# A change to a kernel

A Trainium2 kernel in Tile. Each change is traced through the code before it is run; then its result is given, and at the end why.

## The inputs

From the reference program:

~~~python
D_MODEL = 1024
BATCH = 1
SEQ = 2048
DEPTH = 2
N_EVEN = (DEPTH + 1) // 2
N_ODD = DEPTH // 2
NORM_EPS = 1e-6
RG_WIDTH = D_MODEL
RG_HEADS = 8
RG_HEAD_DIM = RG_WIDTH // RG_HEADS
RG_CONV = 4
RG_C = 8.0
RG_CONV_LEFT = 2
SC_WIDTH = D_MODEL
SC_CONV = 3
SC_CONV_LEFT = 1
EVEN_IN = 2 * RG_WIDTH + 4 * SC_WIDTH
EVEN_MIX = RG_WIDTH + SC_WIDTH
GLA_HEADS = 4
GLA_KEY = D_MODEL // 2
GLA_VAL = D_MODEL
GLA_DK = GLA_KEY // GLA_HEADS
GLA_DV = GLA_VAL // GLA_HEADS
GLA_RANK = 16
GLA_NORMALIZER = 16.0
GLA_CHUNK = 64
ODD_IN = 2 * GLA_KEY + 2 * GLA_VAL + 2 * GLA_RANK
kernel_name = 'hybrid_rglru_shortconv_gla_encoder'
_drawn_inputs = setup_inputs
def setup_inputs(seed: int = 0) -> dict:
    key = jax.random.key(seed)
    ks = jax.random.split(key, 20)
    nrm = jax.random.normal
    f32 = jnp.float32
    lam_a = jax.random.uniform(ks[8], (N_EVEN, 2, RG_WIDTH), f32, minval=0.9, maxval=0.999)
    lam_s = lam_a ** (1.0 / RG_C)
    rg_lambda = jnp.log(lam_s) - jnp.log1p(-lam_s)
    return {
        'x': nrm(ks[0], (BATCH, SEQ, D_MODEL), f32),
        'even_norm_pre': 1.0 + 0.05 * nrm(ks[1], (N_EVEN, D_MODEL), f32),
        'even_norm_post': 1.0 + 0.05 * nrm(ks[2], (N_EVEN, D_MODEL), f32),
        'even_w_in': nrm(ks[3], (N_EVEN, D_MODEL, EVEN_IN), f32) * D_MODEL ** -0.5,
        'rg_conv_w': nrm(ks[4], (N_EVEN, RG_CONV, RG_WIDTH), f32) * RG_CONV ** -0.5,
        'rg_conv_b': 0.01 * nrm(ks[5], (N_EVEN, RG_WIDTH), f32),
        'rg_gate_w': nrm(ks[6], (N_EVEN, 2, 2, RG_HEADS, RG_HEAD_DIM, RG_HEAD_DIM), f32) * RG_HEAD_DIM ** -0.5,
        'rg_gate_b': 0.01 * nrm(ks[7], (N_EVEN, 2, 2, RG_HEADS, RG_HEAD_DIM), f32),
        'rg_lambda': rg_lambda,
        'sc_conv_w': nrm(ks[9], (N_EVEN, SC_CONV, SC_WIDTH), f32) * SC_CONV ** -0.5,
        'even_w_out': nrm(ks[10], (N_EVEN, EVEN_MIX, D_MODEL), f32) * EVEN_MIX ** -0.5,
        'odd_norm_pre': 1.0 + 0.05 * nrm(ks[11], (N_ODD, D_MODEL), f32),
        'odd_norm_post': 1.0 + 0.05 * nrm(ks[12], (N_ODD, D_MODEL), f32),
        'odd_w_in': nrm(ks[13], (N_ODD, D_MODEL, ODD_IN), f32) * D_MODEL ** -0.5,
        'gla_w_gate_lr': nrm(ks[14], (N_ODD, 2, GLA_RANK, GLA_KEY), f32) * GLA_RANK ** -0.5,
        'gla_b_gate': 1.0 + 0.3 * nrm(ks[15], (N_ODD, 2, GLA_KEY), f32),
        'gla_norm_g': 1.0 + 0.05 * nrm(ks[16], (N_ODD, GLA_DV), f32),
        'odd_w_out': nrm(ks[17], (N_ODD, GLA_VAL, D_MODEL), f32) * GLA_VAL ** -0.5,
    }
def setup_inputs(seed=0):
    import zlib
    import numpy as np
    out = dict(_drawn_inputs(seed))
    spreads = {}
    factors = {'rg_gate_b': 8.0}
    for name, (base, spread) in spreads.items():
        noise = np.random.default_rng([zlib.crc32(name.encode()), seed]).standard_normal(out[name].shape)
        drawn = base * np.exp(spread * noise) if base else spread * noise
        out[name] = __import__('jax').numpy.asarray(drawn.astype(out[name].dtype))
    for name, factor in factors.items():
        out[name] = (out[name] * factor).astype(out[name].dtype)
    return out
~~~

## The kernel

This version passes the check below. Parts that the changes do not touch are left out, as marked.

~~~python
from contextlib import ExitStack
import concourse.bass as bass
import concourse.tile as tile
from concourse import mybir
from concourse._compat import with_exitstack
F32 = mybir.dt.float32
F16 = mybir.dt.float16
F32R = mybir.dt.float32r
I32 = mybir.dt.int32
U8 = mybir.dt.uint8
AF = mybir.ActivationFunctionType
ALU = mybir.AluOpType
# ... lines 13 to 16 left out
NCH = 4
CH = 512
# ... lines 19 to 21 left out
EPS = 1e-6
C_GPRE, C_GPOST, C_CW, C_CB, C_GB, C_LAM, C_SW = 0, 8, 16, 48, 56, 88, 104
C_OPRE, C_OPOST, C_BG, C_HG, NPAR = 128, 136, 144, 152, 154
SETS = {
    0: ("exp_and_others", {AF.Exp, AF.Tanh}),
    2: ("sigmoid_and_others", {AF.Sigmoid, AF.Tanh}),
    3: ("sqrt_and_others", {AF.Sqrt}),
    6: ("natural_log_exp_and_others", {AF.Exp, AF.Ln}),
    18: ("silu_and_others", {AF.Silu, AF.Tanh}),
}
HOME = {AF.Exp: 0, AF.Tanh: 2, AF.Sigmoid: 2, AF.Sqrt: 3, AF.Ln: 6, AF.Silu: 18}
SAME = {"P": 0.14, "A": 0.14, "V": 0.14, "G": 0.0, "D": 0.0}
class Ev:
    __slots__ = ("t",)
    def __init__(self):
        self.t = None
class Thread:
    __slots__ = ("gen", "prio", "ready", "req", "eng", "free")
class Order:
    def __init__(self):
        self.free = {"P": 0.0, "A": 0.0, "V": 0.0, "G": 0.0, "D": 0.0}
# ... lines 43 to 48 left out
    def lacks(self, r):
        return len(r) > 2 and r[2] in HOME and (self.table is None or r[2] not in SETS[self.table][1])
# ... lines 51 to 53 left out
    def put(self, name, ident, role=None, t=None):
        p = self.pools[name]
        p["free"].append((self.cur.ready if t is None else t, ident))
        if role is not None:
            p["used"][role] -= 1
    def spawn(self, gen, prio=5):
        th = Thread()
        th.gen, th.prio, th.req, th.eng, th.free = gen, prio, None, None, 0.0
        th.ready = self.cur.ready if self.cur is not None else 0.0
        self.threads.append(th)
        self.threads.sort(key=lambda x: x.prio)
        outer = self.cur
        self.step(th, None)
        self.cur = outer
# ... lines 68 to 75 left out
    def settle(self):
        moved = True
        while moved:
            moved = False
            for th in list(self.threads):
                r = th.req
                if r is None:
                    continue
                if r[0] == "w":
                    if r[1].t is not None:
# ... lines 86 to 99 left out
    def run(self):
        while True:
# ... lines 102 to 105 left out
            for th in self.threads:
# ... lines 107 to 117 left out
                if best is None or k < best[0]:
                    best = (k, th, e, st, cost)
            if best is None:
                raise RuntimeError("stuck: " + repr([(x.prio, x.gen.__name__, x.req) for x in self.threads]))
            _, th, e, st, cost = best
            if e == "A" and self.lacks(th.req):
                self.table = 6 if self.logs and th.req[2] == AF.Exp else HOME[th.req[2]]
# ... lines 125 to 130 left out
def trunk_kernel(ctx: ExitStack, tc: tile.TileContext, xT, w_in, gate_w, w_out, odd_w, lr_w, lr_gw, odd_wo, params, outT):
    nc = tc.nc
    ctx.enter_context(tc.manual_schedule())
    S = Order()
    S.load = nc.scalar.preload_act_table_set
    cpool = ctx.enter_context(tc.tile_pool(name="cst", bufs=1))
# ... lines 137 to 140 left out
    S.pool("ps", 8, dict(bg=5, fg=3))
# ... lines 142 to 145 left out
    S.pool("slot", NSLOT, dict(
        XC=8, XG=2, TMP=3, H=NH, PC=2, XA=2, UA=1, UH=1, R=1, I=1, T=3, A=1, G=2, U=3, Z=2, YH=1,
        WO=8, YC=6, YB=2, XR=4, H2=3, LM=1, WV=4, V=2, VD=2, XS=1, QS=2, E=4, SB=1, O=2, DQ=2, YL=2,
# ... lines 149 to 163 left out
    def bank(cls, shape=(128, 512)):
        i = yield ("get", "ps", cls)
        s = Slot()
        s.id, s.role = i, cls
        s.t = pspool.tile(list(shape), F32, tag=f"p{i}", name=nm("ps"))
        return s
# ... lines 170 to 188 left out
    def nfree(ap):
        n = 1
        for d in ap.shape[1:]:
            n *= d
        return n
    def act(out, in_, func, scale=1.0, bias=None, accum=None):
        n = nfree(in_)
        c = 0.095 + n * 0.000833
        if not isinstance(scale, float):
            c += 0.05
        kw = {}
        if bias is not None:
            kw["bias"] = bias
            c += 0.05
        if accum is not None:
            kw["accum_out"] = accum
            c += 0.2
        yield ("A", c, func)
        nc.scalar.activation(out=out, in_=in_, func=func, scale=scale, **kw)
    def stt(out, in0, scalar, in1, op0, op1):
        yield ("V", 0.067 + nfree(in0) * 0.001042)
        nc.vector.scalar_tensor_tensor(out=out, in0=in0, scalar=scalar, in1=in1, op0=op0, op1=op1)
    def tt(out, in0, in1, op):
        yield ("V", 0.067 + nfree(out) * 0.001042)
        nc.vector.tensor_tensor(out=out, in0=in0, in1=in1, op=op)
    def ts(out, in0, s1, s2, op0, op1=None, fast=True):
        yield ("V", 0.06 + nfree(in0) * (0.0006 if fast else 0.00111))
        if op1 is None:
            nc.vector.tensor_scalar(out=out, in0=in0, scalar1=s1, scalar2=None, op0=op0)
        else:
            nc.vector.tensor_scalar(out=out, in0=in0, scalar1=s1, scalar2=s2, op0=op0, op1=op1)
    def rsq(out, b, scale, eps):
        v = b.t[:, 0:nfree(out)]
        yield from act(out, v, AF.Ln, scale=scale, bias=epsb[:, eps:eps + 1])
        yield from act(out, out, AF.Exp, scale=-0.5)
        yield from stt(v, v, (EPS, EPS / 4096.0)[eps] / scale, out, ALU.add, ALU.mult)
        yield from tt(v, v, out, ALU.mult)
        yield from stt(out, v, 3.0 / scale, out, ALU.subtract, ALU.mult)
        unbank(b)
    def dma(out, in_, nbytes):
        yield ("D", nbytes / 360e3)
        nc.sync.dma_start(out=out, in_=in_)
    def done(ev):
        ev.t = S.cur.ready
    par = cpool.tile([128, NPAR], F32, name="par")
    ones = cpool.tile([128, 128], F32, name="ones")
    ones_r = cpool.tile([128, 128], F32R, name="ones_r")
    ident = cpool.tile([128, 128], F32, name="ident")
    m2 = cpool.tile([128, 128], F32, name="m2")
    tri = cpool.tile([128, 128], U8, name="tri")
    epsb = cpool.tile([128, 2], F32, name="epsb")
    cl = cpool.tile([128, 32], F32, name="cl")
    ssq = cpool.tile([128, 16], F32, name="ssq")
    sex = cpool.tile([128, 16], I32, name="sex")
    sY = cpool.tile([128, 16], I32, name="sY")
    sW = cpool.tile([128, 16], I32, name="sW")
    gsc = cpool.tile([128, 34], F32, name="gsc")
    bng = cpool.tile([128, 8], F32, name="bng")
    crec = cpool.tile([128, 2, 16], F32, name="crec")
    sYf, sWf = sY.bitcast(F32), sW.bitcast(F32)
    def col(c):
        return par[:, c:c + 1]
    ev_par = Ev()
    ev_ones = Ev()
    ev_gp = Ev()
    evPar0 = Ev()
    def consts():
        yield from dma(par, params, 128 * NPAR * 4)
        done(evPar0)
        yield ("V", 0.2)
        nc.vector.memset(ones, 1.0)
        nc.vector.tensor_copy(ones_r, ones)
        nc.vector.memset(epsb[:, 0:1], EPS)
        nc.vector.memset(epsb[:, 1:2], EPS / 4096.0)
        yield ("G", 1.0)
        nc.gpsimd.affine_select(out=ident, in_=ones, pattern=[[1, 128]], compare_op=ALU.is_equal,
                                fill=0.0, base=0, channel_multiplier=-1)
        nc.gpsimd.affine_select(out=m2, in_=ones, pattern=[[-1, 128]], compare_op=ALU.is_gt,
                                fill=0.0, base=0, channel_multiplier=1)
        yield ("V", 0.2)
        nc.vector.tensor_copy(tri, m2)
        nc.vector.tensor_tensor(out=m2, in0=ident, in1=ones, op=ALU.add)
        done(ev_ones)
        yield ("V", 0.1)
        nc.vector.tensor_scalar(out=gsc[:, 26:34], in0=par[:, C_GPRE:C_GPRE + 8], scalar1=-2.0 ** -25, scalar2=None,
                                op0=ALU.mult)
        done(ev_gp)
    def lam_consts():
        yield ("w", evHp[2])
        lam = par[:, C_LAM:C_LAM + 16]
        c0, c1 = cl[:, 0:16], cl[:, 16:32]
        t0 = crec[:, 0, :]
        yield from act(c0, lam, AF.Abs)
        yield from act(c0, c0, AF.Sigmoid, scale=-1.0)
        yield ("V", 2.0)
        nc.vector.tensor_scalar(out=c1, in0=c0, scalar1=-1.0, scalar2=2.0, op0=ALU.mult, op1=ALU.add)
        nc.vector.reciprocal(out=c1, in_=c1)
        nc.vector.tensor_tensor(out=c0, in0=c0, in1=c1, op=ALU.mult)
        nc.vector.tensor_tensor(out=c1, in0=c0, in1=c0, op=ALU.mult)
        nc.vector.memset(t0, 1.0 / 19)
        for j in range(8, -1, -1):
            nc.vector.tensor_tensor(out=t0, in0=t0, in1=c1, op=ALU.mult)
            nc.vector.tensor_scalar(out=t0, in0=t0, scalar1=1.0 / (2 * j + 1), scalar2=None, op0=ALU.add)
        nc.vector.scalar_tensor_tensor(out=t0, in0=c0, scalar=16.0, in1=t0, op0=ALU.mult, op1=ALU.mult)
        nc.vector.tensor_scalar(out=c1, in0=lam, scalar1=-8.0, scalar2=0.0, op0=ALU.mult, op1=ALU.max)
        nc.vector.tensor_tensor(out=c0, in0=c1, in1=t0, op=ALU.add)
        nc.vector.tensor_scalar(out=c1, in0=c0, scalar1=-1.0, scalar2=None, op0=ALU.mult)
        nc.vector.tensor_scalar(out=gsc[:, 0:8], in0=par[:, C_GPOST:C_GPOST + 8], scalar1=-2.0 ** -24, scalar2=None,
                                op0=ALU.mult)
        nc.vector.tensor_scalar(out=gsc[:, 8:16], in0=par[:, C_OPOST:C_OPOST + 8], scalar1=-2.0 ** -21, scalar2=None,
                                op0=ALU.mult)
        nc.vector.tensor_scalar(out=gsc[:, 16:24], in0=par[:, C_OPRE:C_OPRE + 8], scalar1=-2.0 ** -25, scalar2=None,
                                op0=ALU.mult)
        nc.vector.tensor_scalar(out=gsc[:, 24:26], in0=par[:, C_HG:C_HG + 2], scalar1=-2.0 ** -9, scalar2=None,
                                op0=ALU.mult)
        nc.vector.tensor_scalar(out=bng, in0=par[:, C_BG:C_BG + 8], scalar1=-1.0, scalar2=None, op0=ALU.mult)
        done(ev_par)
    W = {}
    class Wt:
        def __init__(self):
            self.ev, self.s, self.raw, self.evr = Ev(), None, None, Ev()
    def w_loader(items):
        for key, src in items:
            w = W[key]
            w.raw = yield from wget("raw", [128, 8, 128], F32)
            S.spawn(fetch(w.raw.t, src, 512 * 1024, w.evr), 2)
    PCT = {}
    ev_pc = Ev()
    def pieces():
        for i in range(3):
            s = yield from wget("hl", [128, 2, 2, 4, 128], F16)
            PCT[i] = s
            for j in range(2):
                S.put("pc", (i, j))
        for i in range(3, 5):
            s = yield from get("PC", [128, 4, 2, 4, 128], F16)
# ... lines 325 to 340 left out
        else:
            S.pools["pc"]["free"].append((S.cur.ready, p.id))
    def pc_drop(i):
        pc_left[i] -= 1
        if pc_left[i] == 0:
            (put if PCT[i].role == "PC" else wput)(PCT[i])
    def pc_close(ids):
        free = S.pools["pc"]["free"]
        for i in ids:
            pc_closing.add(i)
            for x in [x for x in free if x[1][0] == i]:
                free.remove(x)
                pc_drop(i)
    def f32(p):
        return p.t.rearrange("p a k m -> p (a k m)").bitcast(F32).rearrange("p (k m) -> p k m", k=4)
    def wsplit(p, src):
        yield from act(p.t[:, 0], src, AF.Copy, scale=256.0)
        yield from stt(p.t[:, 1], src, 256.0, p.t[:, 0], ALU.mult, ALU.subtract)
    H = [[None, None] for _ in range(NCH)]
    evH = [Ev() for _ in range(NCH)]
    XC = [None] * NCH
    def ones_mm(cls, rhss):
        b = yield from bank(cls)
        for i, r in enumerate(rhss):
            n = nfree(r)
            yield ("P", 0.86 * n / CH)
            nc.tensor.matmul(b.t[:, 0:n], lhsT=ones, rhs=r, start=(i == 0), stop=(i == len(rhss) - 1))
        return b
    def ones_mm2(cls, x, b=None):
        n = nfree(x)
        h = yield from wget("hv", [128, 2, n], F32R)
        yield from act(h.t[:, 0], x, AF.Copy)
        yield from tt(h.t[:, 1], x, h.t[:, 0].bitcast(F32), ALU.subtract)
        if b is None:
            b = yield from bank(cls)
        yield ("P", 0.432 * n / CH)
        for i in range(2):
            nc.tensor.matmul(b.t[:, 0:n], lhsT=ones_r, rhs=h.t[:, i], start=(i == 0), stop=(i == 1))
        wput(h)
        return b
    PIECES = [(0, 256), (256, 256), (512, 512), (1024, 512), (1536, 512)]
    evX = [[Ev(), Ev()] for _ in PIECES]
    evHp = [Ev() for _ in PIECES]
    def x_load(p, hf):
        t0, n = PIECES[p]
        c, o = t0 // CH, t0 % CH
# ... lines 387 to 389 left out
        S.spawn(fetch(XC[c][hf].t[:, :, o:o + n], xT[hf * 4:hf * 4 + 4, :, t0:t0 + n].rearrange("k p t -> p k t"),
                      2048 * n, evX[p][hf]), 0)
    XR0 = {}
# ... lines 393 to 395 left out
        yield from act(h[:, :, 0], x, AF.Copy)
        done(ev)
    evR0 = [Ev() for _ in PIECES]
    NF = 6
    XG = {}
    evXG = [[Ev(), Ev()] for _ in range(2)]
    def x_scale():
        for p in range(2):
            t0, n = PIECES[p]
            for hf in range(2):
                yield ("w", evX[p][hf])
                if p == 0:
                    XG[hf] = yield from get("XG", [128, 4, CH])
                for k in range(4):
                    yield from ts(XG[hf].t[:, k, t0:t0 + n], XC[0][hf].t[:, k, t0:t0 + n], col(C_GPRE + hf * 4 + k), None, ALU.mult)
                done(evXG[p][hf])
    def evac_scaled(key, b, evs):
        yield from dest(key)
        for ev, (t0, n), evr in evs:
            yield ("w", ev)
            yield ("w", evr)
            yield from stt(DST[key].t[:, t0:t0 + n], b.t[:, t0:t0 + n], -(2.0 ** -29), XR0[0].t[:, 0, t0:t0 + n], ALU.mult, ALU.mult)
        count("r0", NF + 1, lambda: put(XR0[0]))
        unbank(b)
        done(evP[key, 0])
    def norm_sum():
        for p, (t0, n) in enumerate(PIECES):
            c, o = t0 // CH, t0 % CH
            sq = []
            for hf in range(2):
                yield ("w", evX[p][hf])
                s = yield from get("TMP", [128, 4, CH])
                sq.append(s)
                yield from act(s.t[:, :, 0:n], XC[c][hf].t[:, :, o:o + n], AF.Square)
            yield from tt(sq[0].t[:, :, 0:n], sq[0].t[:, :, 0:n], sq[1].t[:, :, 0:n], ALU.add)
            put(sq[1])
            b = yield from bank("fg")
            yield from tt(sq[0].t[:, 0:2, 0:n], sq[0].t[:, 0:2, 0:n], sq[0].t[:, 2:4, 0:n], ALU.add)
            nk = 2
            if n < CH:
                yield from tt(sq[0].t[:, 0, 0:n], sq[0].t[:, 0, 0:n], sq[0].t[:, 1, 0:n], ALU.add)
                nk = 1
            yield ("P", 0.86 * nk * n / CH)
# ... lines 439 to 441 left out
            if p == 1:
                XR0[p] = XR0[0]
                r = XR0[0].t[:, 0, 256:512]
                put(sq[0])
            else:
                XR0[p] = sq[0]
            yield from rsq(r, b, 1.0 / (1024 * 4096), 1)
            done(evR0[p])
    def norm_in():
        yield ("w", ev_gp)
        for c in (1, 2, 0, 3):
            p = c + 1
            yield ("w", evR0[p])
            r = XR0[p if c else 0].t[:, 0]
# ... lines 456 to 459 left out
            for hf in range(2):
                for k in range(4):
                    yield from stt(xs[hf][:, k], xs[hf][:, k], gsc[:, 26 + hf * 4 + k:27 + hf * 4 + k], r, ALU.mult, ALU.mult)
                S.spawn(hi_part(xs[hf], hs[hf], evHi[p][hf]), 0)
            if c:
                put(XR0[p])
            else:
                count("r0", NF + 1, lambda: put(XR0[0]))
            for hf in range(2):
                yield ("w", evHi[p][hf])
                yield from tt(hs[hf][:, :, 1], xs[hf], hs[hf][:, :, 0], ALU.subtract)
# ... lines 471 to 493 left out
    def op_maker(x):
# ... lines 495 to 498 left out
        def split(j, src):
            s = yield from get("H", [128, 4, 2, CH], F16)
            yield from act(s.t[:, :, 0], src.t, AF.Copy)
            yield from tt(s.t[:, :, 1], src.t, s.t[:, :, 0], ALU.subtract)
            op_made(x, j, s)
        yield from tt(b11.t, b12.t, b11.t, ALU.subtract)
        S.spawn(split(1, b11), 1)
        yield from tt(b12.t, b22.t, b12.t, ALU.subtract)
        yield from tt(b22.t, b22.t, b11.t, ALU.subtract)
# ... lines 508 to 510 left out
        yield from tt(b21.t, b22.t, b21.t, ALU.subtract)
# ... lines 512 to 525 left out
    for key in order:
        W[key] = Wt()
        for c in range(NCH):
# ... lines 529 to 548 left out
        for i, key in enumerate(order):
# ... lines 550 to 567 left out
    def gw_split(key):
        for c in GWAFT.get(key, ()):
# ... lines 570 to 573 left out
            yield from act(t[:, 0], w.raw.t, AF.Copy, scale=256.0)
            yield from stt(t[:, 1], w.raw.t, 256.0, t[:, 0], ALU.mult, ALU.subtract)
# ... lines 576 to 579 left out
    for key in first:
        for hf in range(2):
            evWP[key, hf] = Ev()
    for pair in pairs:
# ... lines 584 to 587 left out
        for key in first:
# ... lines 589 to 598 left out
        for key in first:
            yield from gw_split(key)
        S.spawn(w_split_pairs(), 2)
    def w_split_pairs():
        for pair in pairs:
            ra, rb = W[pair[0]], W[pair[1]]
            tmp = yield from pget()
            s = f32(tmp)
# ... lines 607 to 617 left out
            yield from tt(a21, a11, a21, ALU.subtract)
            yield from op(2, a12)
            yield from tt(s, s, a11, ALU.subtract)
            yield from op(3, s)
            yield from tt(a12, a12, s, ALU.subtract)
            pput(tmp)
# ... lines 624 to 655 left out
        for b, (x, _) in enumerate(BLOCKS):
# ... lines 657 to 676 left out
    DST = {}
    ROLE = dict(xa="XA", gc="G", xb="U", gb="U", zb="U", za="Z")
    evAlloc = Ev()
    def dest(key):
        if key not in DST:
            DST[key] = None
            s = yield from get(ROLE[key[0]], [128, T])
            DST[key] = s
# ... lines 685 to 689 left out
    def evac_plain(key, c, b, ev):
        yield from dest(key)
        yield ("w", ev)
        yield from act(DST[key].t[:, c * CH:(c + 1) * CH], b.t, AF.Copy, scale=U12)
        unbank(b)
        done(evP[key, c])
    def mm3(b, sl, wp, op, k4, osl, start, stop):
        for i, k in enumerate(k4):
# ... lines 698 to 700 left out
            nc.tensor.matmul(b.t[:, sl], lhsT=wh, rhs=hi, start=s, stop=False, skip_group_check=True)
            nc.tensor.matmul(b.t[:, sl], lhsT=wh, rhs=lo, start=False, stop=False, skip_group_check=True)
            nc.tensor.matmul(b.t[:, sl], lhsT=wl, rhs=hi, start=False, stop=e, skip_group_check=True)
    R4 = range(4)
    ALL = slice(0, CH)
    def plain(key, c):
        b = yield from bank("bg")
# ... lines 708 to 715 left out
    def quad(pair, blk, fin, ofin):
        x = BLOCKS[blk][0]
        ka, kb = pair
        sl = [slice((2 * x + i) * CH, (2 * x + i + 1) * CH) for i in range(2)]
        ev = {n: Ev() for n in ("P1", "P5", "C11", "U2", "C12", "P4", "U3", "s1", "s5", "s2", "s4")}
        bk = {}
        def copies():
            yield from dest(ka)
            yield from dest(kb)
            for n, b, s, key, i in (("P1", "A", "s1", ka, 0), ("P5", "E", "s5", kb, 1), ("U2", "A", "s2", ka, 1),
                                    ("P4", "D", "s4", kb, 0)):
                yield ("w", ev[n])
                yield from act(DST[key].t[:, sl[i]], bk[b].t, AF.Copy, scale=U12)
# ... lines 729 to 731 left out
        def sums():
            for n, b, s, key, i, op in (("C11", "B", "s1", ka, 0, ALU.add), ("C12", "E", "s2", ka, 1, ALU.add),
                                        ("U3", "A", "s5", kb, 1, ALU.add), ("U3", "A", "s4", kb, 0, ALU.subtract)):
                yield ("w", ev[n])
                yield ("w", ev[s])
                d = DST[key].t[:, sl[i]]
                yield from stt(d, bk[b].t, U12, d, ALU.mult, op)
# ... lines 739 to 745 left out
        for j, (b, new, n, after) in enumerate(prod):
            if new:
                bk[b] = yield from bank("bg")
# ... lines 749 to 761 left out
    def bg_even():
        for keys, ps in ((first[:3], PIECES[:2]), (first[3:], [(0, CH)])):
            evs = {}
            bs = {}
            for key in keys:
                b = bs[key] = yield from bank("bg")
                evs[key] = [(Ev(), pc, evR0[i if len(ps) > 1 else 1]) for i, pc in enumerate(ps)]
                S.spawn(evac_scaled(key, b, evs[key]), 0)
            for p, (t0, n) in enumerate(ps):
                for key in keys:
                    yield ("w", W[key].evr)
                    for hf in range(2):
# ... lines 774 to 777 left out
                        for k in range(hf * 4, hf * 4 + 4):
                            nc.tensor.matmul(bs[key].t[:, t0:t0 + n], lhsT=W[key].raw.t[:, k],
                                             rhs=XG[hf].t[:, k % 4, t0:t0 + n], start=k == 0, stop=k == 7,
# ... lines 781 to 786 left out
        for c in range(1, NCH):
            for key in first:
                yield from plain(key, c)
                if c == NCH - 1:
# ... lines 791 to 810 left out
    def yfin(ki, y):
        yh = yield from get("YH", [128, T])
        yield from act(yh.t, y.t, AF.Square, accum=ssq[:, ki:ki + 1])
# ... lines 814 to 826 left out
        yield from act(hi, y.t, AF.Copy, scale=sYf[:, ki:ki + 1])
        yield from stt(lo, y.t, sYf[:, ki:ki + 1], hi, ALU.mult, ALU.subtract)
# ... lines 829 to 838 left out
    def rg_front():
        for c in range(8):
            for ch in range(NCH):
                yield ("w", evP[("xa", c), ch])
            xa = DST[("xa", c)]
# ... lines 844 to 846 left out
            yield from act(ua.t, xa.t, AF.Identity, scale=w(2), bias=col(C_CB + c))
            u, x = ua.t, xa.t
            yield from stt(u[:, 2:], x[:, :T - 2], w(0), u[:, 2:], ALU.mult, ALU.add)
            yield from stt(u[:, 1:], x[:, :T - 1], w(1), u[:, 1:], ALU.mult, ALU.add)
            yield from stt(u[:, :T - 1], x[:, 1:], w(3), u[:, :T - 1], ALU.mult, ALU.add)
            put(xa)
            uh = yield from get("UH", [128, 2, T], F16)
            yield from act(uh.t[:, 0], u, AF.Copy, scale=16.0)
            yield from stt(uh.t[:, 1], u, 16.0, uh.t[:, 0], ALU.mult, ALU.subtract)
            UA[c], UH[c] = ua, uh
            done(evUA[c])
    def gate_mm(c, dg, ch):
        b = yield from bank("fg")
# ... lines 860 to 866 left out
    def rg_gates():
        for c in range(8):
            yield ("w", evUA[c])
            yield ("w", evGW[c])
            for d in range(2):
                for g in range(2):
# ... lines 873 to 875 left out
                    evq = [Ev() for _ in range(NCH)]
                    bq = [None] * NCH
                    def sig(s=s, d=d, g=g, evq=evq, bq=bq, c=c):
                        for ch in range(NCH):
                            yield ("w", evq[ch])
                            yield from act(s.t[:, ch * CH:(ch + 1) * CH], bq[ch].t, AF.Sigmoid, scale=2.0 ** -12,
                                           bias=col(C_GB + (d * 2 + g) * 8 + c))
# ... lines 883 to 885 left out
                    for ch in range(NCH):
# ... lines 887 to 893 left out
    def rg_dir(c, d):
# ... lines 895 to 899 left out
        yield from act(tt_.t, R.t, AF.Tanh, scale=ca)
# ... lines 901 to 906 left out
        yield from act(a.t, R.t, AF.Exp, scale=cn)
        yield from act(R.t, a.t, AF.Square)
        yield from stt(tt_.t, R.t, 1.0, tt_.t, ALU.add, ALU.mult)
# ... lines 910 to 922 left out
    def rg_join(c):
# ... lines 924 to 928 left out
        for ch in range(NCH):
            yield ("w", evP[("za", c), ch])
        z = DST[("za", c)]
# ... lines 932 to 935 left out
    def sc_main():
        for c in range(8):
            for ch in range(NCH):
                yield ("w", evP[("gc", c), ch])
                yield ("w", evP[("xb", c), ch])
            g, u = DST[("gc", c)], DST[("xb", c)]
# ... lines 942 to 944 left out
            yield from act(g.t, u.t, AF.Identity, scale=w(1))
            yield from stt(g.t[:, 1:], u.t[:, :T - 1], w(0), g.t[:, 1:], ALU.mult, ALU.add)
            yield from stt(g.t[:, :T - 1], u.t[:, 1:], w(2), g.t[:, :T - 1], ALU.mult, ALU.add)
            put(u)
            for key, silu in ((("zb", c), True), (("gb", c), False)) if c == 0 else ((("gb", c), False), (("zb", c), True)):
                for ch in range(NCH):
                    yield ("w", evP[key, ch])
                z = DST[key]
# ... lines 953 to 969 left out
    def wo_split():
        yield ("w", evAlloc)
        for ki in range(16):
# ... lines 973 to 977 left out
            yield from act(t[:, 0], WR[ki].t, AF.Copy, scale=sWf[:, ki:ki + 1])
            yield from stt(t[:, 1], WR[ki].t, sWf[:, ki:ki + 1], t[:, 0], ALU.mult, ALU.subtract)
# ... lines 980 to 982 left out
    evYC = {(c, ki): Ev() for c in range(NCH) for ki in range(16)}
    def yc_loader():
        yield ("w", evAlloc)
        for c in range(NCH):
# ... lines 987 to 997 left out
    evO = {(c, m): Ev() for c in range(NCH) for m in range(8)}
# ... lines 999 to 1006 left out
    def bg_wo():
        yield ("w", ev_proj)
        S.pools["ps"]["caps"].update(bg=6, fg=2)
        for c in range(NCH):
            if c == 0:
                bs = []
                for m in range(4):
                    b = yield from bank("bg")
# ... lines 1015 to 1027 left out
            for m in ms:
                b = yield from bank("bg")
# ... lines 1030 to 1043 left out
    x1_d = [[drams.tile([128, 4, CH], F32, tag=f"x1{c}{h}", name=f"x1{c}{h}") for h in range(2)] for c in range(NCH)]
    evX1 = [Ev() for _ in range(NCH)]
    evH2 = [Ev() for _ in range(NCH)]
    evRest = Ev()
    XR = {}
    evXR = {(c, h): Ev() for c in range(NCH) for h in range(2)}
    def xr_loader():
        yield ("w", evAlloc)
        yield ("w", ev_proj)
        for c in range(NCH):
# ... lines 1054 to 1060 left out
    def evac_norm(obs, evs, yb, tmp, nt, scale, g, n=CH):
        for m in range(8):
# ... lines 1063 to 1065 left out
            yield from act(tmp.t[:, j], b.t[:, 0:n], AF.Square, scale=scale)
            yield from act(yb[m // 4].t[:, m % 4], b.t[:, 0:n], AF.Copy, scale=g[:, m:m + 1])
            unbank(b)
            if m:
                yield from tt(tmp.t[:, 0], tmp.t[:, 0], tmp.t[:, j], ALU.add)
    def post_even():
        yield ("w", ev_proj)
        for c in range(NCH):
# ... lines 1074 to 1078 left out
            tmp = yield from wget("hv", [128, 2, CH], F32)
            yield from evac_norm({m: _LazyOB(OB, c, m) for m in range(8)}, [evO[c, m] for m in range(8)], yb, tmp, 1, 2.0 ** -13, gsc[:, 0:8])
            b = yield from ones_mm2("fg", tmp.t[:, 0])
            r = tmp.t[:, 1]
# ... lines 1083 to 1096 left out
            b = yield from ones_mm2("fg", y[:, 0])
            yield from rsq(r, b, 1.0 / (1024 * 4096), 1)
            if c == NCH - 1:
                for s in yb:
                    put(s)
            for hf in range(2):
                x = XR[c, hf].t
                for k in range(4):
                    yield from stt(x[:, k], x[:, k], gsc[:, 16 + hf * 4 + k:17 + hf * 4 + k], r, ALU.mult, ALU.mult)
# ... lines 1106 to 1109 left out
            wput(tmp)
# ... lines 1111 to 1124 left out
    def op2_make(x, j, src):
        s = yield from get("H2", [128, 4, 2, CH], F16)
        yield from act(s.t[:, :, 0], src.t, AF.Copy)
        yield from tt(s.t[:, :, 1], src.t, s.t[:, :, 0], ALU.subtract)
# ... lines 1129 to 1131 left out
    def op2_rest(x):
# ... lines 1133 to 1135 left out
        yield from tt(b11.t, b12.t, b11.t, ALU.subtract)
        S.spawn(op2_make(x, 1, b11), 1)
        yield from tt(b12.t, b22.t, b12.t, ALU.subtract)
        yield ("w", evOp2[x, 4])
        yield from tt(b22.t, b22.t, b11.t, ALU.subtract)
# ... lines 1141 to 1144 left out
        yield from tt(b21.t, b22.t, b21.t, ALU.subtract)
# ... lines 1146 to 1156 left out
    for _, us in OBLK:
# ... lines 1158 to 1167 left out
        if key[0] in ("va", "vb"):
# ... lines 1169 to 1176 left out
    for key, _ in items_odd:
# ... lines 1178 to 1204 left out
    def w_prep():
# ... lines 1206 to 1208 left out
        for hf in range(2):
# ... lines 1210 to 1212 left out
            yield from act(p.t[:, 0], src, AF.Copy, scale=1024.0)
            lo = p.t[:, 1, :, 96:128]
            yield from stt(lo, src[:, :, 96:128], 1024.0, p.t[:, 0, :, 96:128], ALU.mult, ALU.subtract)
# ... lines 1216 to 1226 left out
        for u in UNITS:
# ... lines 1228 to 1230 left out
            if u == UNITS[0]:
# ... lines 1232 to 1236 left out
                yield from act(wz, raw, AF.Copy, scale=256.0)
                yield from stt(wz[32:64], raw[32:64], 256.0, wz[32:64], ALU.mult, ALU.subtract)
# ... lines 1239 to 1249 left out
    def prep(ra, rb, save, out=False):
        tmp = yield from pget()
        s = f32(tmp)
# ... lines 1253 to 1279 left out
        yield from tt(a21, a11, a21, ALU.subtract)
        S.spawn(op(6, a21), 3)
        yield ("w", evo[1])
        yield from tt(s, s, a11, ALU.subtract)
        S.spawn(op(3, s), 3)
        yield ("w", evo[2])
        yield from tt(a12, a12, s, ALU.subtract)
# ... lines 1287 to 1289 left out
        pput(tmp)
    evPrep = Ev()
    evRaw = Ev()
    def wz_load():
# ... lines 1294 to 1301 left out
        yield ("G", 2.0)
# ... lines 1303 to 1329 left out
        for b, (x, _) in enumerate(OBLK):
# ... lines 1331 to 1345 left out
    def lr_mm(c):
        x = c // 2
        b = yield from bank("bg")
# ... lines 1349 to 1360 left out
    for c in range(NCH):
# ... lines 1362 to 1372 left out
    def seven(u, blk, sub, alloc, dst, sc, after, wfin, ofin):
        ev = {n: Ev() for n in ("P1", "P5", "C11", "U2", "C12", "P4", "U3", "s1", "s5", "s2", "s4")}
        bk = {}
        def copies():
            yield from alloc()
            for n, b, s, a, i in (("P1", "A", "s1", 0, 0), ("P5", "E", "s5", 1, 1), ("U2", "A", "s2", 0, 1),
                                  ("P4", "D", "s4", 1, 0)):
                yield ("w", ev[n])
                yield from act(dst(a, i), bk[b].t, AF.Copy, scale=sc[a])
# ... lines 1382 to 1384 left out
        def sums():
            for n, b, s, a, i, op in (("C11", "B", "s1", 0, 0, ALU.add), ("C12", "E", "s2", 0, 1, ALU.add),
                                      ("U3", "A", "s5", 1, 1, ALU.add), ("U3", "A", "s4", 1, 0, ALU.subtract)):
# ... lines 1388 to 1390 left out
                yield from stt(d, bk[b].t, sc[a], d, ALU.mult, op)
# ... lines 1392 to 1398 left out
        for j, (b, new, n, dep) in enumerate(prod):
            if new:
                bk[b] = yield from bank("bg", (128, 512) if sub is None else (128, 2, 256))
# ... lines 1402 to 1406 left out
            if sub is None:
# ... lines 1408 to 1411 left out
            if wfin and sub is None:
# ... lines 1413 to 1440 left out
    def unit_v(p, blk, wfin, ofin):
        x = OBLK[blk][0]
        hs = (2 * p, 2 * p + 1)
        def alloc():
            for h in hs:
                if V[h][x] is None:
# ... lines 1447 to 1485 left out
    def bg_odd():
        yield ("w", ev_wodone)
        S.pools["ps"]["caps"].update(bg=4, fg=4)
        S.logs = True
        seen = set()
        units = dict(qk=unit_qk, v=unit_v, r=unit_r)
        for blk, (x, us) in enumerate(OBLK):
# ... lines 1493 to 1507 left out
    def lr_thread():
# ... lines 1509 to 1511 left out
        for c in range(NCH):
            yield ("w", evP[("lr", 0), c])
            b = P.pop((("lr", 0), c))
            sl = slice(c * CH, (c + 1) * CH)
            yield from act(lr[:, sl], b.t, AF.Copy, scale=2.0 ** -10)
            yield from stt(lr[64:96, sl], b.t[64:96], 2.0 ** -10, lr[64:96, sl], ALU.mult, ALU.subtract)
# ... lines 1518 to 1521 left out
    CRT = [[cpool.tile([128, 16], F32, name=f"cr{i}{d}") for d in range(2)] for i in range(4)]
    g_d = {(hd, d): drams.tile([128, T], F32, tag=f"gl{hd}{d}", name=f"gld{hd}{d}") for hd in range(4) for d in range(2)}
    evGd = {k: Ev() for k in g_d}
    def decays(d):
# ... lines 1526 to 1528 left out
        for hd in range(4):
# ... lines 1530 to 1532 left out
            for c in range(NCH):
                b = yield from bank("fg")
                sl = slice(c * CH, (c + 1) * CH)
                yield ("P", 0.216)
                nc.tensor.matmul(b.t, lhsT=WZ[0][:, d, hd * 128:(hd + 1) * 128], rhs=lr[:, sl], start=True, stop=True)
                yield from act(t1.t[:, sl], b.t, AF.Abs, scale=2.0 ** -12, bias=col(bc))
                yield from act(t2.t[:, sl], b.t, AF.Relu, scale=-(2.0 ** -12), bias=bng[:, d * 4 + hd:d * 4 + hd + 1])
                unbank(b)
            yield from act(t1.t, t1.t, AF.Exp, scale=-1.0)
            yield from act(t1.t, t1.t, AF.Ln, bias=1.0)
# ... lines 1543 to 1553 left out
            yield from tt(dv, cv, cv[:, :, rp:rp + 1].to_broadcast([128, 16, 128]), ALU.subtract)
# ... lines 1555 to 1564 left out
            yield from act(rng, rng, AF.Exp, scale=-1.0 / 16)
# ... lines 1566 to 1569 left out
    def phase1(hd, d):
# ... lines 1571 to 1576 left out
        yield from act(t1.t, t2.t, AF.Exp, scale=-1.0 / 16)
        yield from act(t2.t, t2.t, AF.Exp, scale=1.0 / 16)
# ... lines 1579 to 1587 left out
        for hd in range(4):
# ... lines 1589 to 1596 left out
    def gla(hd):
# ... lines 1598 to 1601 left out
        if hd == 3:
            S.pools["slot"]["caps"].update(YL=4)
# ... lines 1604 to 1625 left out
        evOc = [Ev() for _ in range(NCH)]
        def scores():
            for q in (3, 0, 2, 1):
                bs = []
                for d in range(2):
                    b = yield from bank("fg", (128, 4, 128))
# ... lines 1632 to 1643 left out
        def transposes(d):
            for q in ((0, 1, 2, 3) if d == 0 else (3, 2, 1, 0)):
                yield ("w", evSc[q])
                b = yield from bank("fg", (128, 4, 128))
# ... lines 1648 to 1653 left out
        def states(d):
# ... lines 1655 to 1657 left out
            for n in ns:
# ... lines 1659 to 1663 left out
                b = yield from bank("fg", (128, 256))
# ... lines 1665 to 1670 left out
                if done_first:
                    yield from tt(dst, b.t, prev, ALU.add)
                    yield from act(dst, dst, AF.Copy, scale=crt[:, n:n + 1])
                else:
                    yield from act(dst, b.t, AF.Copy, scale=crt[:, n:n + 1])
# ... lines 1676 to 1678 left out
        def gather(b, n2, d, lo, ni):
            if (d == 0) == (n2 < 4):
                for et in range(2):
                    yield from act(o[et].t[:, (2 * n2 + lo) * 128:(2 * n2 + lo + ni) * 128],
                                   b.t[:, et, lo:lo + ni].rearrange("p i t -> p (i t)"), AF.Copy)
# ... lines 1684 to 1687 left out
            for et in range(2):
                dst = o[et].t[:, (2 * n2 + lo) * 128:(2 * n2 + lo + ni) * 128]
                yield from tt(dst, b.t[:, et, lo:lo + ni].rearrange("p i t -> p (i t)"), dst, ALU.add)
            if n2 == 7:
                for et in range(2):
                    yield from act(o[et].t[:, 1920:2048], b.t[:, et, 1], AF.Copy)
            unbank(b)
            done(evFull[n2])
            if evFull[n2 ^ 1].t is not None:
                done(evOc[n2 // 2])
        def outs_b():
            for n2 in range(7, -1, -1):
                b = yield from bank("fg", (128, 2, 2, 128))
                ni = 1 if n2 == 7 else 2
                for i in range(ni - 1, -1, -1):
# ... lines 1703 to 1705 left out
                    for et in range(2):
                        nc.tensor.matmul(b.t[:, et, i], lhsT=SB(n)[:, et * 128:et * 128 + 128], rhs=qe[1][:, n],
# ... lines 1708 to 1710 left out
        def outs_f():
            for n2 in range(8):
                b = yield from bank("fg", (128, 2, 2, 128))
                for i in range(2):
# ... lines 1715 to 1719 left out
                    for et in range(2):
                        es = slice(et * 128, et * 128 + 128)
                        nc.tensor.matmul(b.t[:, et, i], lhsT=vv(n)[:, es], rhs=xs.t[:, n], start=True, stop=(n == 0))
                        if n:
                            nc.tensor.matmul(b.t[:, et, i], lhsT=SF(n)[:, es], rhs=qe[0][:, n], start=False, stop=True)
# ... lines 1725 to 1734 left out
        for c in range(NCH):
            yield ("w", evOc[c])
        for d in range(2):
            put(QE[hd, d])
            put(KE[hd, d])
        for s in V[hd]:
            put(s)
        put(xs)
        put(sfb)
        done(evGLA[hd])
        if hd == 3:
            S.pools["ps"]["caps"].update(bg=6)
    evPost = [Ev() for _ in range(4)]
    evGet3 = Ev()
    def gpost(hd, o, evOc):
        if hd:
            yield ("w", evPost[hd - 1])
        yield ("w", evOc[CORD[0]])
        tp = yield from wget("hv", [128, 2, CH], F32)
        evR = [Ev() for _ in range(NCH)]
        evG = [Ev() for _ in range(NCH)]
        YL = {}
        evYL = {c: Ev() for c in range(NCH)}
        S.spawn(g_loader(hd, YL, evYL), 1)
        S.spawn(gpost_out(hd, o, tp, evR, evG, YL, evYL), 3)
        for p, c in enumerate(CORD):
            yield ("w", evOc[c])
            if p >= 2:
                yield ("w", evG[CORD[p - 2]])
            x = tp.t[:, p % 2]
            sl = slice(c * CH, (c + 1) * CH)
            yield from act(x, o[0].t[:, sl], AF.Square)
            b = yield from bank("fg")
            yield from act(b.t, o[1].t[:, sl], AF.Square)
            yield from tt(x, b.t, x, ALU.add)
            yield from ones_mm2("fg", x, b)
            yield from rsq(x, b, 1.0 / 256, 0)
            done(evR[c])
    CORD = (1, 2, 0, 3)
    def g_loader(hd, YL, evYL):
        for c in CORD:
            yield ("w", evRd[hd][c // 2])
            YL[c] = yield from get("YL", [128, T])
            yield from dma(YL[c].t[:, 0:1024].rearrange("p (a t) -> p a t", a=2),
                           r_d[hd][c // 2][:, :, (c % 2) * CH:(c % 2 + 1) * CH], 512 * 1024)
            done(evYL[c])
    def yn(c):
        return 4 * CH if c == CORD[3] else 7 * CH
    def y_out(hd, c, yl):
        n = yn(c)
        yield from dma(yo_d[hd][c][:, 0:n], yl.t.bitcast(F16)[:, 0:n], 256 * n)
        put(yl)
        done(evYO[hd, c])
    def y_ops(hd, c, o, yl):
        yv = yl.t.bitcast(F16).rearrange("p (j a t) -> p j a t", j=8, a=2)
        (b11, b12), (b21, b22) = [[o[et].t[:, c * CH + i * 256:c * CH + i * 256 + 256] for i in range(2)] for et in range(2)]
        ev = [Ev() for _ in range(8)]
        def split(j, src):
            yield from act(yv[:, j, 0], src, AF.Copy, scale=4.0)
            yield from stt(yv[:, j, 1], src, 4.0, yv[:, j, 0], ALU.mult, ALU.subtract)
# ... lines 1795 to 1801 left out
        else:
            S.spawn(split(4, b22), 2)
            js = (0, 1, 2, 3, 4, 6)
            yield ("w", ev[0])
            yield from tt(b11, b12, b11, ALU.subtract)
            S.spawn(split(1, b11), 2)
            yield from tt(b12, b22, b12, ALU.subtract)
            S.spawn(split(6, b12), 2)
            yield ("w", ev[4])
            yield from tt(b22, b22, b11, ALU.subtract)
            S.spawn(split(3, b22), 2)
            yield ("w", ev[2])
            yield from tt(b21, b22, b21, ALU.subtract)
            yield from split(5, b21)
        for j in js:
            yield ("w", ev[j])
        if hd == 3:
            YC2[c, 3] = yl
            done(evYC2[c, 3])
        else:
            S.spawn(y_out(hd, c, yl), 1)
        count(("o", hd), 4, lambda: [put(s) for s in o])
    def gpost_out(hd, o, tp, evR, evG, YL, evYL):
        for p, c in enumerate(CORD):
            sl = slice(c * CH, (c + 1) * CH)
            yield ("w", evR[c])
            yield ("w", evYL[c])
            for et in range(2):
                g = YL[c].t[:, et * CH:(et + 1) * CH]
                ot = o[et].t[:, sl]
                yield from stt(ot, ot, gsc[:, 24 + et:25 + et], tp.t[:, p % 2], ALU.mult, ALU.mult)
                if et:
                    done(evG[c])
                yield from tt(ot, g, ot, ALU.mult)
            S.spawn(y_ops(hd, c, o, YL[c]), 2)
        wput(tp)
        if hd == 3:
            S.pools["slot"]["caps"].update(YC2=6)
        done(evPost[hd])
    yo_d = [[drams.tile([128, 2 * T], F16, tag=f"yo{h}{c}", name=f"yod{h}{c}") for c in range(NCH)] for h in range(4)]
    evYO = {(h, c): Ev() for h in range(4) for c in range(NCH)}
    WQ = {}
    evWQ = [Ev() for _ in range(8)]
    def wq_loader():
        yield ("w", evGet3)
        for j in range(8):
            yield ("w", evWQd[j])
            WQ[j] = yield from get("WO2", [128, 4, 2, 512], F16)
            S.spawn(fetch(WQ[j].t, wq_d[j], 2 ** 20, evWQ[j]), 4)
    YC2 = {}
    evYC2 = {(c, h): Ev() for c in range(NCH) for h in range(4)}
    def yc2_loader():
        yield ("w", evGet3)
        for c in CORD:
            for h in range(3):
                yield ("w", evYO[h, c])
# ... lines 1858 to 1863 left out
    BLK = [(512, 512), (1024, 512), (0, 512), (1536, 256), (1792, 256)]
# ... lines 1865 to 1872 left out
    def wq_seven(blk):
# ... lines 1874 to 1887 left out
        def sums(mb):
            for n, b, s, a, i, op in (("C11", "B", "s1", 0, 0, ALU.add), ("C12", "E", "s2", 0, 1, ALU.add),
                                      ("U3", "A", "s5", 1, 1, ALU.add), ("U3", "A", "s4", 1, 0, ALU.subtract)):
# ... lines 1891 to 1904 left out
        def product(j, mb, hs):
            b, new, n, dep = prod[j]
            if new and hs[0] == 0:
                bk[b, mb] = yield from bank("bg", (128, 2, 256))
# ... lines 1909 to 1931 left out
    def zb_get():
        yield ("w", evGLA[3])
        for blk, (t0, n) in enumerate(BLK):
# ... lines 1935 to 1939 left out
    def bg_wq():
        yield ("w", ev_oproj)
        for blk, (t0, n) in enumerate(BLK):
            c, o = t0 // CH, (t0 % CH) // 256
            if n == CH:
                yield from wq_seven(blk)
            else:
                for m in range(8):
                    b = yield from bank("bg")
# ... lines 1949 to 1962 left out
    evZX = {(c, h): Ev() for c in range(NCH) for h in range(2)}
# ... lines 1964 to 1969 left out
                ZX[c, hf] = s
                yield from dma(s.t, x1_d[c][hf], 2 ** 20)
                done(evZX[c, hf])
    def post_odd():
        yield ("w", ev_oproj)
        for blk in range(len(BLK)):
            S.spawn(post_block(blk), 2)
    def post_block(blk):
        t0, n = BLK[blk]
        c, o = t0 // CH, t0 % CH
        yield ("w", evZB[blk])
        yb = ZB[blk]
        tmp = yield from get("TMP", [128, 4, n])
        if n == CH:
            for i, (a, mb) in enumerate(((0, 0), (0, 1), (1, 0), (1, 1))):
                yield ("w", evF[blk, 2 * a + mb])
                q = tmp.t[:, 0:2] if i == 0 else tmp.t[:, 2:4]
                yield from act(q, yb[a].t[:, 2 * mb:2 * mb + 2], AF.Square, scale=2.0 ** -10)
                if i:
                    yield from tt(tmp.t[:, 0:2], tmp.t[:, 0:2], q, ALU.add)
            yield from tt(tmp.t[:, 0], tmp.t[:, 0], tmp.t[:, 1], ALU.add)
            b = yield from ones_mm2("fg", tmp.t[:, 0])
        else:
            yield from evac_norm({m: _LazyOB(FB, blk, m) for m in range(8)}, [evF[blk, m] for m in range(8)], yb, tmp,
                                 3, 2.0 ** -10, gsc[:, 8:16], n)
            b = yield from ones_mm("fg", [tmp.t[:, 0]])
        r = tmp.t[:, 1]
        yield from rsq(r, b, 1.0 / 1024, 0)
        for hf in range(2):
            yield ("w", evZX[c, hf])
            x, y = ZX[c, hf].t[:, :, o:o + n], yb[hf].t
            yield from tt(y, y, r[:, None, :].to_broadcast([128, 4, n]), ALU.mult)
            if n == CH:
                for k in range(4):
                    yield from stt(x[:, k], y[:, k], gsc[:, 8 + hf * 4 + k:9 + hf * 4 + k], x[:, k], ALU.mult, ALU.add)
            else:
                yield from tt(x, x, y, ALU.add)
            S.spawn(out_dma(blk, hf, x), 0)
            put(yb[hf])
        put(tmp)
    def out_dma(blk, hf, x):
        t0, n = BLK[blk]
        c = t0 // CH
        yield from dma(outT[hf * 4:hf * 4 + 4, :, t0:t0 + n].rearrange("k p t -> p k t"), x, 2048 * n)
# ... lines 2014 to 2107 left out
~~~

## The check

Each version is built for the chip and then run in the instruction-level simulator with its race detector on. The run must end, and the outputs must be finite and agree with the reference within bounds. A version can fail by a data race, a semaphore race, a deadlock, NaN or inf, wrong values, a read of memory that it has not written, or a refusal by the build. The simulator fills memory that was never written with NaN and refuses most reads of bytes that still belong to an earlier tile. Tile gives a tile its slot at its first write; tiles of one tag take their slots in the order in which the code first writes them, while other ready work may be reordered; a deadlock over slots is found when the kernel is built.

## Change 1, to the kernel above

~~~diff
--- before.py
+++ after.py
@@ -218,12 +218,8 @@
         else:
             nc.vector.tensor_scalar(out=out, in0=in0, scalar1=s1, scalar2=s2, op0=op0, op1=op1)
     def rsq(out, b, scale, eps):
-        v = b.t[:, 0:nfree(out)]
-        yield from act(out, v, AF.Ln, scale=scale, bias=epsb[:, eps:eps + 1])
-        yield from act(out, out, AF.Exp, scale=-0.5)
-        yield from stt(v, v, (EPS, EPS / 4096.0)[eps] / scale, out, ALU.add, ALU.mult)
-        yield from tt(v, v, out, ALU.mult)
-        yield from stt(out, v, 3.0 / scale, out, ALU.subtract, ALU.mult)
+        yield ("G", 0.1 + nfree(out) * 0.002)
+        nc.gpsimd.tensor_scalar(out=out, in0=b.t[:, 0:nfree(out)], scalar1=(EPS, EPS / 4096.0)[eps] / scale, scalar2=-0.5, op0=ALU.add, op1=ALU.pow)
         unbank(b)
     def dma(out, in_, nbytes):
         yield ("D", nbytes / 360e3)
@@ -236,7 +232,6 @@
     ident = cpool.tile([128, 128], F32, name="ident")
     m2 = cpool.tile([128, 128], F32, name="m2")
     tri = cpool.tile([128, 128], U8, name="tri")
-    epsb = cpool.tile([128, 2], F32, name="epsb")
     cl = cpool.tile([128, 32], F32, name="cl")
     ssq = cpool.tile([128, 16], F32, name="ssq")
     sex = cpool.tile([128, 16], I32, name="sex")
@@ -258,8 +253,6 @@
         yield ("V", 0.2)
         nc.vector.memset(ones, 1.0)
         nc.vector.tensor_copy(ones_r, ones)
-        nc.vector.memset(epsb[:, 0:1], EPS)
-        nc.vector.memset(epsb[:, 1:2], EPS / 4096.0)
         yield ("G", 1.0)
         nc.gpsimd.affine_select(out=ident, in_=ones, pattern=[[1, 128]], compare_op=ALU.is_equal,
                                 fill=0.0, base=0, channel_multiplier=-1)
@@ -270,7 +263,7 @@
         nc.vector.tensor_tensor(out=m2, in0=ident, in1=ones, op=ALU.add)
         done(ev_ones)
         yield ("V", 0.1)
-        nc.vector.tensor_scalar(out=gsc[:, 26:34], in0=par[:, C_GPRE:C_GPRE + 8], scalar1=-2.0 ** -25, scalar2=None,
+        nc.vector.tensor_scalar(out=gsc[:, 26:34], in0=par[:, C_GPRE:C_GPRE + 8], scalar1=2.0 ** 9, scalar2=None,
                                 op0=ALU.mult)
         done(ev_gp)
     def lam_consts():
@@ -293,13 +286,13 @@
         nc.vector.tensor_scalar(out=c1, in0=lam, scalar1=-8.0, scalar2=0.0, op0=ALU.mult, op1=ALU.max)
         nc.vector.tensor_tensor(out=c0, in0=c1, in1=t0, op=ALU.add)
         nc.vector.tensor_scalar(out=c1, in0=c0, scalar1=-1.0, scalar2=None, op0=ALU.mult)
-        nc.vector.tensor_scalar(out=gsc[:, 0:8], in0=par[:, C_GPOST:C_GPOST + 8], scalar1=-2.0 ** -24, scalar2=None,
+        nc.vector.tensor_scalar(out=gsc[:, 0:8], in0=par[:, C_GPOST:C_GPOST + 8], scalar1=2.0 ** -8, scalar2=None,
                                 op0=ALU.mult)
-        nc.vector.tensor_scalar(out=gsc[:, 8:16], in0=par[:, C_OPOST:C_OPOST + 8], scalar1=-2.0 ** -21, scalar2=None,
+        nc.vector.tensor_scalar(out=gsc[:, 8:16], in0=par[:, C_OPOST:C_OPOST + 8], scalar1=2.0 ** -5, scalar2=None,
                                 op0=ALU.mult)
-        nc.vector.tensor_scalar(out=gsc[:, 16:24], in0=par[:, C_OPRE:C_OPRE + 8], scalar1=-2.0 ** -25, scalar2=None,
+        nc.vector.tensor_scalar(out=gsc[:, 16:24], in0=par[:, C_OPRE:C_OPRE + 8], scalar1=2.0 ** 9, scalar2=None,
                                 op0=ALU.mult)
-        nc.vector.tensor_scalar(out=gsc[:, 24:26], in0=par[:, C_HG:C_HG + 2], scalar1=-2.0 ** -9, scalar2=None,
+        nc.vector.tensor_scalar(out=gsc[:, 24:26], in0=par[:, C_HG:C_HG + 2], scalar1=2.0 ** 4, scalar2=None,
                                 op0=ALU.mult)
         nc.vector.tensor_scalar(out=bng, in0=par[:, C_BG:C_BG + 8], scalar1=-1.0, scalar2=None, op0=ALU.mult)
         done(ev_par)
@@ -414,7 +407,7 @@
         for ev, (t0, n), evr in evs:
             yield ("w", ev)
             yield ("w", evr)
-            yield from stt(DST[key].t[:, t0:t0 + n], b.t[:, t0:t0 + n], -(2.0 ** -29), XR0[0].t[:, 0, t0:t0 + n], ALU.mult, ALU.mult)
+            yield from stt(DST[key].t[:, t0:t0 + n], b.t[:, t0:t0 + n], 2.0 ** 5, XR0[0].t[:, 0, t0:t0 + n], ALU.mult, ALU.mult)
         count("r0", NF + 1, lambda: put(XR0[0]))
         unbank(b)
         done(evP[key, 0])
~~~

### Trace

1. The diff, hunk by hunk.
 - `rsq`: five instructions (Ln and Exp on ScalarE, three on VectorE that write the bank `v` and `out`) become one `nc.gpsimd.tensor_scalar` with `in0=b.t[:, 0:nfree(out)]`, add then pow, and `out` in SBUF.
 - `epsb`: the tile `[128, 2]` F32 is removed from `cpool`.
 - `consts`: the two memsets of `epsb` are removed.
 - `gsc[:, 26:34]`: factor -2^-25 becomes 2^9.
 - `gsc[:, 0:8]`, `8:16`, `16:24`, `24:26`: -2^-24, -2^-21, -2^-25, -2^-9 become 2^-8, 2^-5, 2^9, 2^4.
 - `evac_scaled`: scalar -(2^-29) becomes 2^5.

2. What does the old `rsq` return? With v the sum and e = eps/scale, out0 is about (scale·v + EPS')^-0.5. Since scale·(v+e) = scale·v + eps, write w = v + e, so out0 = y with y ≈ (scale·w)^-0.5. The third instruction gives v = w·y, the fourth v = w·y², about 1/scale. The fifth gives (w·y² - 3/scale)·y, about -2y/scale. So the old result is -(2/scale)·(scale·w)^-0.5 = -2·scale^-1.5·w^-0.5. The new result is w^-0.5. The ratio old/new is -2·scale^-1.5.

3. Do the constants compensate for that ratio?
 - For scale 1/(1024·4096) = 2^-22 the ratio is -2·2^33 = -2^34. The consumers are `gsc[:, 26:34]` and `gsc[:, 16:24]`: -2^-25 · -2^34 = 2^9, which matches. `evac_scaled`: -2^-29 · -2^34 = 2^5, which matches.
 - For scale 1/1024 = 2^-10 the ratio is -2·2^15 = -2^16. `gsc[:, 8:16]`: -2^-21 · -2^16 = 2^-5, a match. `gsc[:, 0:8]`: -2^-24 · -2^16 = 2^-8, a match if the left-out call in `post_even` uses scale 1/1024; that line is not printed.
 - For scale 1/256 = 2^-8 the ratio is -2·2^12 = -2^13. `gsc[:, 24:26]`: -2^-9 · -2^13 = 2^4, a match.
 The arithmetic is therefore consistent wherever the lines are printed.

4. Is the eps term right? The tuple `(EPS, EPS / 4096.0)[eps] / scale` is the same expression that the old third instruction added to v. With eps=1 and scale 2^-22 it is (1e-6/4096)·2^22 = 1e-6·1024. The base of the power is a sum of squares plus a positive number, so pow(-0.5) meets no negative or zero base. No NaN arises from the formula.

5. Is every reader of `epsb` gone? Its printed uses are the allocation, the two memsets and the `bias=` in `rsq`; all four leave together. Whether a left-out line reads it cannot be seen. The removal of the memsets takes no wait away: `done(ev_ones)` still follows the later instructions of `consts`.

6. Which memory does the new instruction read? `in0=b.t[:, 0:nfree(out)]`. What is `b`? In `norm_sum` it is set by `b = yield from bank("fg")`. `bank` allocates `s.t = pspool.tile(list(shape), F32, tag=f"p{i}", ...)`, with `i` drawn from `S.pool("ps", 8, ...)`: eight entries, the number of PSUM banks.
 The `pspool` creation line is left out, but the matmul outputs decide its space: `ones_mm2` issues `nc.tensor.matmul(b.t[:, 0:n], lhsT=ones_r, rhs=h.t[:, i], ...)`, and the Trainium skill states that TensorE writes to PSUM only. `b.t` is therefore a PSUM tile in any kernel that passes.

7. May GpSimd read that tile? The Trainium skill's PSUM page says that GpSimd has neither a read nor a write port to PSUM, and that any GpSimd operation with a PSUM operand fails the compiler back end's verifier with "GPSIMD Instructions cannot access PSUM". The instruction names its engine explicitly, `nc.gpsimd.tensor_scalar`, so no engine pick can route it elsewhere.
 Could a copy to SBUF stand in between? In `rsq` no line precedes it except the `yield ("G", ...)`, which is a request to the kernel's own ordering object for a cost on queue G; it moves no data. The operand is illegal.

8. Is the instruction always built? The first trip is `norm_sum`, p=0: n=256, `yield from rsq(r, b, 1.0 / (1024 * 4096), 1)`, so the operand is `b.t[:, 0:256]`, 1 KiB of one bank. A middle trip, in `gpost`: `ones_mm2("fg", x, b)` writes the bank, then `rsq(x, b, 1.0 / 256, 0)` reads 512 columns of it. The last trips, in `post_block`, read 512 or 256 columns of a bank from `ones_mm2` or `ones_mm`. No branch skips the call; loops are plain Python over `PIECES`, `range(NCH)`, `CORD` and `BLK`. Every `rsq` call has the same fault.

9. Remaining places. Does queue "G" exist in the ordering? `self.free` and `SAME` both have key "G", and `consts` already yields it, so no KeyError arises from the printed lines. `put`/`unbank` follow the instruction as before, so bank accounting is unchanged. `S.logs = True` and the table choice affect only ACT requests; with the Ln and Exp of `rsq` gone, other Ln/Exp users still choose sets through `lacks`. The `epsb` removal frees 8 bytes of data per partition, so space does not grow. `out` is F32 in SBUF, legal for GpSimd as an output. Whether `pow` as `op1` is accepted on GpSimd, the Trainium skill does not say; the verdict does not need it.

10. Weighing: the scale factors form a consistent rewrite in the printed lines, so wrong values are not the expected failure. The PSUM operand on GpSimd is met when the kernel is built, before any simulation, and is certain on every schedule. The forecast is a refusal by the build, on the first `rsq` from `norm_sum`.

Verdict before the run: the build refuses it (chance of passing: 2 in 100).

### Result

The version was refused by the build.

~~~text
AssertionError: tensor_scalar on nc.gpsimd: op0=add and op1=pow must each be one of bypass, add, subtract, mult, max, min, is_equal, is_gt, is_ge, is_le, is_lt, the Pool engine's TENSOR_SCALAR op set (neuron-cc: NCC_IXCG966 "Instruction engine check failed (Pool)"; a bit-vector op pair is a Vector-engine-only form there, NCC_IBIR766). not_equal and the bit-vector ops run on nc.vector.tensor_scalar; divide, pow, mod and abs_max on neither engine's tensor_scalar
  line 129, in run: self.step(th, None)
  line 71, in step: th.req = th.gen.send(val)
  line 441, in norm_sum: yield from rsq(r, b, 1.0 / (1024 * 4096), 1)
  line 222, in rsq: nc.gpsimd.tensor_scalar(out=out, in0=b.t[:, 0:nfree(out)], scalar1=(EPS, EPS / 4096.0)[eps] / scale, scalar2=-0.5, op0=ALU.add, op1=ALU.pow)
~~~

## Why change 1 failed

Another version passed the same check. Against the failing version (the hunks that bear on the fault; 5 others are left out):

~~~diff
--- before.py
+++ after.py
@@ -218,8 +218,12 @@
         else:
             nc.vector.tensor_scalar(out=out, in0=in0, scalar1=s1, scalar2=s2, op0=op0, op1=op1)
     def rsq(out, b, scale, eps):
-        yield ("G", 0.1 + nfree(out) * 0.002)
-        nc.gpsimd.tensor_scalar(out=out, in0=b.t[:, 0:nfree(out)], scalar1=(EPS, EPS / 4096.0)[eps] / scale, scalar2=-0.5, op0=ALU.add, op1=ALU.pow)
+        v = b.t[:, 0:nfree(out)]
+        yield from act(out, v, AF.Ln, scale=scale, bias=epsb[:, eps:eps + 1])
+        yield from act(out, out, AF.Exp, scale=-0.5)
+        yield from stt(v, v, (EPS, EPS / 4096.0)[eps] / scale, out, ALU.add, ALU.mult)
+        yield from tt(v, v, out, ALU.mult)
+        yield from stt(out, v, 3.0 / scale, out, ALU.subtract, ALU.mult)
         unbank(b)
     def dma(out, in_, nbytes):
         yield ("D", nbytes / 360e3)
@@ -232,6 +236,7 @@
     ident = cpool.tile([128, 128], F32, name="ident")
     m2 = cpool.tile([128, 128], F32, name="m2")
     tri = cpool.tile([128, 128], U8, name="tri")
+    epsb = cpool.tile([128, 2], F32, name="epsb")
     cl = cpool.tile([128, 32], F32, name="cl")
     ssq = cpool.tile([128, 16], F32, name="ssq")
     sex = cpool.tile([128, 16], I32, name="sex")
@@ -253,6 +258,8 @@
         yield ("V", 0.2)
         nc.vector.memset(ones, 1.0)
         nc.vector.tensor_copy(ones_r, ones)
+        nc.vector.memset(epsb[:, 0:1], EPS)
+        nc.vector.memset(epsb[:, 1:2], EPS / 4096.0)
         yield ("G", 1.0)
         nc.gpsimd.affine_select(out=ident, in_=ones, pattern=[[1, 128]], compare_op=ALU.is_equal,
                                 fill=0.0, base=0, channel_multiplier=-1)
@@ -263,7 +270,7 @@
         nc.vector.tensor_tensor(out=m2, in0=ident, in1=ones, op=ALU.add)
         done(ev_ones)
         yield ("V", 0.1)
-        nc.vector.tensor_scalar(out=gsc[:, 26:34], in0=par[:, C_GPRE:C_GPRE + 8], scalar1=2.0 ** 9, scalar2=None,
+        nc.vector.tensor_scalar(out=gsc[:, 26:34], in0=par[:, C_GPRE:C_GPRE + 8], scalar1=-2.0 ** -25, scalar2=None,
                                 op0=ALU.mult)
         done(ev_gp)
     def lam_consts():
@@ -286,13 +293,13 @@
         nc.vector.tensor_scalar(out=c1, in0=lam, scalar1=-8.0, scalar2=0.0, op0=ALU.mult, op1=ALU.max)
         nc.vector.tensor_tensor(out=c0, in0=c1, in1=t0, op=ALU.add)
         nc.vector.tensor_scalar(out=c1, in0=c0, scalar1=-1.0, scalar2=None, op0=ALU.mult)
-        nc.vector.tensor_scalar(out=gsc[:, 0:8], in0=par[:, C_GPOST:C_GPOST + 8], scalar1=2.0 ** -8, scalar2=None,
+        nc.vector.tensor_scalar(out=gsc[:, 0:8], in0=par[:, C_GPOST:C_GPOST + 8], scalar1=-2.0 ** -24, scalar2=None,
                                 op0=ALU.mult)
-        nc.vector.tensor_scalar(out=gsc[:, 8:16], in0=par[:, C_OPOST:C_OPOST + 8], scalar1=2.0 ** -5, scalar2=None,
+        nc.vector.tensor_scalar(out=gsc[:, 8:16], in0=par[:, C_OPOST:C_OPOST + 8], scalar1=-2.0 ** -21, scalar2=None,
                                 op0=ALU.mult)
-        nc.vector.tensor_scalar(out=gsc[:, 16:24], in0=par[:, C_OPRE:C_OPRE + 8], scalar1=2.0 ** 9, scalar2=None,
+        nc.vector.tensor_scalar(out=gsc[:, 16:24], in0=par[:, C_OPRE:C_OPRE + 8], scalar1=-2.0 ** -25, scalar2=None,
                                 op0=ALU.mult)
-        nc.vector.tensor_scalar(out=gsc[:, 24:26], in0=par[:, C_HG:C_HG + 2], scalar1=2.0 ** 4, scalar2=None,
+        nc.vector.tensor_scalar(out=gsc[:, 24:26], in0=par[:, C_HG:C_HG + 2], scalar1=-2.0 ** -9, scalar2=None,
                                 op0=ALU.mult)
         nc.vector.tensor_scalar(out=bng, in0=par[:, C_BG:C_BG + 8], scalar1=-1.0, scalar2=None, op0=ALU.mult)
         done(ev_par)
@@ -407,7 +415,7 @@
         for ev, (t0, n), evr in evs:
             yield ("w", ev)
             yield ("w", evr)
-            yield from stt(DST[key].t[:, t0:t0 + n], b.t[:, t0:t0 + n], 2.0 ** 5, XR0[0].t[:, 0, t0:t0 + n], ALU.mult, ALU.mult)
+            yield from stt(DST[key].t[:, t0:t0 + n], b.t[:, t0:t0 + n], -(2.0 ** -29), XR0[0].t[:, 0, t0:t0 + n], ALU.mult, ALU.mult)
         count("r0", NF + 1, lambda: put(XR0[0]))
         unbank(b)
         done(evP[key, 0])
~~~

The changed `rsq` issues `nc.gpsimd.tensor_scalar(... op0=ALU.add, op1=ALU.pow)`. The rule that decides comes from the message: each of the two ops of a Pool `tensor_scalar` must be in a listed set. `add` is in it; `pow` is not, and the message adds that `pow` runs on neither engine's `tensor_scalar`, so a move to `nc.vector` would not help.

The order of events: `norm_sum` reaches `yield from rsq(r, b, 1.0 / (1024 * 4096), 1)`, the first call built; its generator resumes after the "G" request, the builder checks the ops and asserts. The PSUM operand is not named there.

The hunk of the repair that removes the fault restores the Ln and Exp on ScalarE and the three VectorE instructions. The `epsb` tile and its two memsets come back with it, because the Ln takes its bias from `epsb`; the old factors in `gsc` and `evac_scaled` come back because the old result is -2·scale^-1.5 times the new one. That is a cure: no `pow` and no Pool instruction on a PSUM bank remains in `rsq`.

On a chip. The build refuses this version, so no program exists and nothing reaches a chip.

The trace in hindsight. The outcome was reached by a cause other than the one reported: steps 6 and 7 blamed the PSUM operand `b.t[:, 0:nfree(out)]`, the message the op `pow`. Step 9 came nearest and left it open: "Whether `pow` as `op1` is accepted on GpSimd, the Trainium skill does not say". The result settles that doubt: it is refused.

The recount holds: ratios -2^34, -2^16 and -2^13, and factors 2^9, 2^5, 2^-5, 2^-8 and 2^4.

The PSUM fault rests on the skill page's verifier rule, and its refusal is not run; the passing version does not have it. The match for `gsc[:, 0:8]` rested on a left-out call, as step 3 said.

To carry over. When arithmetic moves to a Pool `tensor_scalar`, check both ops against that engine's op set as well as the memory of every operand; by the message `pow` is in neither engine's set, and by the Trainium skill GpSimd cannot touch PSUM.
